# A change to a kernel

A Trainium2 kernel in Tile for eight cores. Each change is traced through the code before it is run; then its result is given, and at the end why.

## The inputs

From the reference program:

~~~python
D_MODEL = 1024
BATCH = 1
SEQ = 1024
DEPTH = 1
D_MIX = D_MODEL
RET_WIDTH = D_MIX // 2
RET_HEADS = 4
RET_HEAD_DIM = RET_WIDTH // RET_HEADS
RET_CHUNK = 128
ROPE_BASE = 10000.0
SSM_WIDTH = D_MIX - RET_WIDTH
SSM_GROUP = 16
SSM_GROUPS = SSM_WIDTH // SSM_GROUP
SSM_STATE = 64
DT_MIN = 1e-3
DT_MAX = 1e-1
D_FF = 4 * D_MODEL
NORM_EPS = 1e-6
IN_COLS = 4 * RET_WIDTH + SSM_WIDTH
kernel_name = "hymba_retnet_s5_sandwich_block"
_first_inputs = setup_float32
~~~

The reference program's inputs, by name, type and shape, before any split over the cores:

~~~text
x: bfloat16 [1, 1024, 1024]
norm_mix_pre: bfloat16 [1, 1024]
norm_mix_post: bfloat16 [1, 1024]
w_in: bfloat16 [1, 1024, 2560]
ret_gn_gain: bfloat16 [1, 512]
ssm_lambda_re: bfloat16 [1, 32, 64]
ssm_lambda_im: bfloat16 [1, 32, 64]
ssm_log_dt: bfloat16 [1, 32]
ssm_b_re: bfloat16 [1, 32, 64, 16]
ssm_b_im: bfloat16 [1, 32, 64, 16]
ssm_c_re: bfloat16 [1, 32, 16, 64]
ssm_c_im: bfloat16 [1, 32, 16, 64]
ssm_d: bfloat16 [1, 512]
w_glu: bfloat16 [1, 512, 1024]
w_out: bfloat16 [1, 1024, 1024]
norm_mlp_pre: bfloat16 [1, 1024]
norm_mlp_post: bfloat16 [1, 1024]
w_ff1: bfloat16 [1, 1024, 4096]
w_ff2: bfloat16 [1, 4096, 1024]
~~~

## The kernel

This version passes the check below.

~~~python
import math
import ml_dtypes
import numpy as np
from concourse import bass, mybir
from concourse.masks import make_identity
from concourse.kernels.custom_comms.operand import DstId, remote_transfer
from concourse.libnrt import (
    TRN2_NUM_CORES_PER_NODE,
    PhysicalAddress,
    get_dma_mask_from_physical,
    logical_to_physical_core_id,
)
NODE = TRN2_NUM_CORES_PER_NODE
G8 = [list(range(8))]
BF = mybir.dt.bfloat16
F32 = mybir.dt.float32
ALU = mybir.AluOpType
ACTF = mybir.ActivationFunctionType
EPS = 1e-6
H = 4
NB = 64
NM = 9 + NB + 1
TWO_PI = 2.0 * math.pi
SIN_PI = 3.1415925
MAGIC = 12582912.0
QUAD = ("core_b", "hbm")
HP = ((0, 2), (2, 4), (4, 8))
GLUF = 2.0
def input_shard_spec():
    return {
        "x": (None, "core_a", None),
        "ret_gn_gain": (None, QUAD),
        "ssm_lambda_re": (None, QUAD, None),
        "ssm_lambda_im": (None, QUAD, None),
        "ssm_log_dt": (None, QUAD),
        "ssm_b_re": (None, QUAD, None, None),
        "ssm_b_im": (None, QUAD, None, None),
        "ssm_c_re": (None, QUAD, None, None),
        "ssm_c_im": (None, QUAD, None, None),
        "ssm_d": (None, QUAD),
        "w_ff1": (None, None, QUAD),
        "w_ff2": (None, QUAD, None),
    }
def _core_constants():
    lg = np.log(1.0 - np.exp(np.linspace(math.log(1.0 / 32), math.log(1.0 / 512), H)))
    i = np.arange(128, dtype=np.float64)
    half = 64
    inv = 10000.0 ** (-np.arange(half, dtype=np.float32) / half)
    pos = np.arange(1024, dtype=np.float32)[:, None] * inv[None, :].astype(np.float32)
    rope = np.stack([np.cos(pos), np.sin(pos)], axis=1)
    rope = rope.reshape(2, 4, 128, 2, 64).transpose(0, 2, 1, 3, 4)
    out = np.zeros((8, 128, 140), np.float32)
    for r in range(8):
        h = r % 4
        mask = np.where(i[None, :] >= i[:, None], np.exp(-(i[:, None] + 1) * lg[h]), 0.0)
        out[r, :, 0:128] = mask * 128 ** -0.5
        out[r, :, 132] = np.exp((i + 1) * lg[h])
        for n in range(4):
            out[r, :, 128 + n] = np.exp((511 - 128 * n - i) * lg[h]) * 128 ** -0.5
            out[r, :, 133 + n] = np.exp(128 * n * lg[h])
        for n in range(3):
            out[r, :, 137 + n] = np.exp(-128 * (3 - n) * lg[h])
    return out, np.ascontiguousarray(rope).astype(ml_dtypes.bfloat16)
def _shared_constants():
    p = np.arange(128)
    mean4 = (p[:, None] % 32 == p[None, :] % 32) / 1024.0
    sel = p[:, None] % 32 == np.arange(32)[None, :]
    return np.concatenate([mean4, sel], axis=1).astype(np.float32)
def _arms(tc):
    for arm in tc.SwitchCoreId([mybir.EngineType.Pool], n=2 * NODE):
        rank = arm.logical % 8
        base = arm.logical - rank
        phys = [
            logical_to_physical_core_id(base + r, arm.node_id_4 & 1, trn_type="TRN2")
            for r in range(8)
        ]
        yield arm, rank, phys
def _masks(me, targets, per):
    taken, out = 0, []
    for t in targets:
        free = get_dma_mask_from_physical(me, t) & ~taken
        mine = [e for e in range(16) if free >> e & 1][:per]
        assert len(mine) == per
        m = sum(1 << e for e in mine)
        taken |= m
        out.append(m)
    return out
def _send(tcc, me, targets, per, sem, srcs, dsts):
    masks = _masks(me, targets, per)
    tr = []
    for t, m, s, d in zip(targets, masks, srcs, dsts):
        pa = PhysicalAddress.from_phys(t)
        tr.append(remote_transfer(dst_ids=[DstId(rid=pa.rid, pnc=pa.pnc)], dma_engine_mask=m,
                                  remote_sem=sem.sem, src=s, dst=d))
    tcc.remote_dma_fused(tr)
def kernel(tc, ins, outs):
    nc = tc.nc
    V, S, P, T = nc.vector, nc.scalar, nc.gpsimd, nc.tensor
    out = outs[0]
    c_core, c_rope = _core_constants()
    corec = nc.inline_tensor(c_core, name="corec")
    ropec = nc.inline_tensor(c_rope, name="ropec")
    multc = nc.inline_tensor(np.stack([np.broadcast_to(512 * q + 8 * np.arange(NB + 1), (128, NB + 1)) for q in range(2)]).astype(np.float32), name="multc")
    sharedc = nc.inline_tensor(_shared_constants(), name="sharedc")
    with tc.sbuf_pool(name="main", bufs=1) as mp:
        pse = tc.psum_pool(name="ps", bufs=1)
        psp, nbank = pse.__enter__(), 4
        ep = tc.sbuf_pool(name="early", bufs=1)
        sb = ep.__enter__()
        def st(shape, dt, name):
            return sb.tile(shape, dt, name=name)
        def mt_(shape, dt, name):
            return mp.tile(shape, dt, name=name)
        def ps(shape, dt, name):
            return psp.tile(shape, dt, name=name, tag="bank", bufs=nbank)
        def bank4(name):
            return psp.tile([128, 4, 512], F32, name=name, tag="quad", bufs=1)
        def dep(dma, gate):
            tc.add_manual_dep(dma.ins, gate.ins.name, mybir.DependencyInfo(mybir.DependencyClass.Sync, mybir.DependencyReason.DATA))
        man = tc.manual_schedule(engines={mybir.EngineType.PE, mybir.EngineType.Activation, mybir.EngineType.DVE, mybir.EngineType.Pool,
                                          mybir.EngineType.SP})
        man.__enter__()
        zero1 = st([128, 1], F32, "zero1")
        V.memset(zero1[:], 0.0)
        warm = mt_([128, 512], BF, "warm")
        V.memset(warm[:], 1.0)
        ones = mt_([128, 128], BF, "ones")
        V.memset(ones[:], 1.0)
        par = st([128, 3, 4], BF, "par")
        dum = st([128, 2], F32, "dum")
        S.activation(out=dum[:, 0:1], in_=zero1[:], func=ACTF.Exp)
        for h2 in range(2):
            sl = slice(64 * h2, 64 * h2 + 64)
            S.dma_start(out=par[sl, 2], in_=ins["ssm_log_dt"][0].rearrange("(a b) -> b a", b=2)[h2].partition_broadcast(64))
        S.dma_start(out=par[:, 0], in_=ins["ssm_lambda_re"][0].rearrange("(a b) p -> (b p) a", b=2))
        S.dma_start(out=par[:, 1], in_=ins["ssm_lambda_im"][0].rearrange("(a b) p -> (b p) a", b=2))
        pida = nc.scalar.partition_id()
        jqa = pida % 4
        identf = mt_([128, 128], F32, "identf")
        make_identity(nc, identf[:])
        identf = identf[:]
        ident = mt_([128, 128], BF, "ident")
        V.tensor_copy(out=ident[:], in_=identf)
        xT = st([128, 8, 512], BF, "xT")
        for h2 in range(2):
            nc.sync.dma_start_transpose(out=xT[:, 4 * h2:4 * h2 + 4], in_=ins["x"][0, :, 512 * h2:512 * h2 + 512])
        pid = nc.sync.partition_id()
        jq = pid % 4
        wsrc = ins["w_in"][0].rearrange("(kt p) (b h c) -> p kt b h c", p=128, b=5, h=4)
        def wslice(b, jq):
            return wsrc[:, :, b, bass.ds(jq, 1), :].rearrange("p k h c -> p k (h c)")
        wu = st([128, 8, 128], BF, "wu")
        wkv = st([128, 2, 8, 128], BF, "wkv")
        nc.sync.dma_start(out=wkv[:, 0], in_=wslice(1, jq))
        nc.sync.dma_start(out=wkv[:, 1], in_=wslice(2, jq))
        gr = st([8, 2, 128], BF, "gr")
        P.dma_start(out=gr[:, 0], in_=ins["norm_mix_pre"][0].rearrange("(k p) -> k p", p=128))
        P.dma_start(out=gr[:, 1], in_=ins["norm_mlp_pre"][0].rearrange("(k p) -> k p", p=128))
        mtt = st([128, NM], F32, "mtt")
        P.iota(mtt[:, 0:9], pattern=[[1, 9]], base=0, channel_multiplier=0, allow_small_or_imprecise_dtypes=True)
        mt = mtt[:]
        S.dma_start(out=mtt[:, 9:NM], in_=multc[bass.ds(pida // 4, 1)].rearrange("q p n -> (q p) n"))
        bri = st([128, 2, 4, 16], BF, "bri")
        P.dma_start(out=bri[:, 0], in_=ins["ssm_b_re"][0].rearrange("(a b) p c -> (b p) a c", b=2))
        P.dma_start(out=bri[:, 1], in_=ins["ssm_b_im"][0].rearrange("(a b) p c -> (b p) a c", b=2))
        cn = st([128, 2, 2, 64], BF, "cn")
        P.dma_start(out=cn[:, 0, 0], in_=ins["ssm_c_re"][0].rearrange("g c p -> (g c) p"))
        P.dma_start(out=cn[:, 1, 0], in_=ins["ssm_c_im"][0].rearrange("g c p -> (g c) p"))
        dsk = st([128, 1], BF, "dsk")
        shct = mt_([128, 160], F32, "shct")
        nc.sync.dma_start(out=shct[:], in_=sharedc[:, :])
        cct = mt_([128, 140], F32, "cct")
        nc.sync.dma_start(out=cct[:], in_=corec[bass.ds(pid, 1), :, :].rearrange("r p f -> (r p) f"))
        rope = st([128, 4, 2, 64], BF, "rope")
        nc.sync.dma_start(out=rope[:], in_=ropec[bass.ds(pid // 4, 1)].rearrange("q p n t c -> (q p) n t c"))
        wqg = st([128, 2, 8, 128], BF, "wqg")
        nc.sync.dma_start(out=wqg[:, 0], in_=wslice(0, jq))
        nc.sync.dma_start(out=wqg[:, 1], in_=wslice(3, jq))
        gng = st([128, 1], BF, "gng")
        gnf = st([128, 1], F32, "gnf")
        nc.sync.dma_start(out=gng[:], in_=ins["ret_gn_gain"][0].rearrange("(c o) -> c o", o=1))
        nc.sync.dma_start(out=dsk[:], in_=ins["ssm_d"][0].rearrange("(c o) -> c o", o=1))
        wg = mt_([128, 4, 1024], BF, "wg")
        wo = mt_([128, 8, 1024], BF, "wo")
        w1 = mt_([128, 8, 1024], BF, "w1")
        def rows(t, name, q):
            return nc.sync.dma_start(out=t[:, 2 * q:2 * q + 2], in_=ins[name][0, 256 * q:256 * q + 256].rearrange("(k p) c -> p k c", p=128))
        rows(wg, "w_glu", 0)
        rows(wg, "w_glu", 1)
        xo = mt_([128, 1024], BF, "xo")
        nc.sync.dma_start(out=xo[:], in_=ins["x"][0, bass.ds(jq * 128, 128), :])
        gpost = mt_([128, 1024], BF, "gpost")
        nc.sync.dma_start(out=gpost[:], in_=ins["norm_mix_post"][0].partition_broadcast(128))
        gpl = mt_([128, 256], BF, "gpl")
        gsrc = ins["norm_mlp_post"][0].rearrange("(b f) -> b f", b=4).unsqueeze(1).to_broadcast([4, 32, 256])
        nc.sync.dma_start(out=gpl[:], in_=gsrc)
        def warmup(n, wps=None):
            wps = ps([128, 512], F32, "wps")[:] if wps is None else wps
            for _ in range(n):
                T.matmul(wps, lhsT=ones[:], rhs=warm[:], start=True, stop=True)
        warmup(6)
        Bx = st([128, 2, 8, 128], BF, "Bx")
        Cx = st([128, 2, 9, 4, 32], BF, "Cx")
        V.memset(Bx[:], 0.0)
        V.memset(Cx[:], 0.0)
        nhalf = mt_([128, 4], F32, "nhalf")
        P.memset(nhalf[:], -0.5)
        inb = mt_([128, 128], F32, "inb")
        P.memset(inb[:], 0.0)
        ins0 = mt_([128, 8], F32, "ins0")
        P.memset(ins0[:], 0.0)
        W = st([128, 2, 4, NB + 1], F32, "W")
        P.memset(W[:, :, :, 0], 0.0)
        mean4 = shct[:, 0:128]
        msg = st([128, 128], F32, "msg")
        msgs = st([128, 8], F32, "msgs")
        ym = mt_([128, 2, 4, 128], BF, "ym")
        hA = [mt_([128, 4, k1 - k0, 128], BF, "hA%d" % k0) for k0, k1 in HP]
        pr = mt_([128, 4, 4, 256], BF, "pr")
        fin = mt_([128, 4, 2, 4, 256], BF, "fin")
        x1l = mt_([128, 4, 256], BF, "x1l")
        e4l = mt_([128, 4], F32, "e4l")
        gT_ps = ps([128, 2, 8], BF, "gT_ps")
        for q in range(2):
            T.transpose(out=gT_ps[:, q], in_=gr[:, q], identity=ident[0:8, 0:8])
        gT = mt_([128, 2, 8], F32, "gT")
        V.tensor_copy(out=gT[:], in_=gT_ps[:])
        xg = st([128, 8, 512], BF, "xg")
        def gain(k):
            if k in (1, 3, 7):
                S.activation(out=xg[:, k], in_=xT[:, k], func=ACTF.Copy, scale=gT[:, 0, k:k + 1])
            else:
                V.tensor_scalar(out=xg[:, k], in0=xT[:, k], scalar1=gT[:, 0, k:k + 1], scalar2=None, op0=ALU.mult)
        dt = st([128, 4], F32, "dt")
        S.activation(out=dt[:], in_=par[:, 2], func=ACTF.Exp)
        S.dma_start(out=wu[:], in_=wslice(4, jqa))
        gain(1)
        gain(0)
        pp = st([128, 16], F32, "pp")
        pa, pb, plr, pli = (pp[:, 4 * q:4 * q + 4] for q in range(4))
        V.tensor_scalar(out=plr, in0=par[:, 0], scalar1=-1e-4, scalar2=None, op0=ALU.min)
        V.tensor_copy(out=pli, in_=par[:, 1])
        V.tensor_tensor(out=pa, in0=plr, in1=dt[:], op=ALU.mult)
        V.scalar_tensor_tensor(out=pb, in0=pli, scalar=1.0 / TWO_PI, in1=dt[:], op0=ALU.mult, op1=ALU.mult)
        ea = st([128, 4, 9], F32, "ea")
        V.tensor_tensor(out=ea[:], in0=pa.unsqueeze(2).to_broadcast([128, 4, 9]), in1=mt[:, 0:9].unsqueeze(1).to_broadcast([128, 4, 9]), op=ALU.mult)
        S.activation(out=ea[:], in_=ea[:], func=ACTF.Exp)
        S.activation(out=dum[:, 1:2], in_=ea[:, 0, 0:1], func=ACTF.Sin)
        gram = [ps([128, 128], F32, "gram")[:] for _ in range(4)]
        puq = bank4("puq")
        for kh in range(2):
            for n in range(4):
                for k in range(4 * kh, 4 * kh + 4):
                    xn = xT[:, k, 128 * n:128 * n + 128]
                    T.matmul(gram[n], lhsT=xn, rhs=xn, start=(k == 0), stop=(k == 7))
            warmup(3, puq[:, 0])
        f = st([128, 4, 4], F32, "f")
        P.tensor_tensor(out=f[:, 0], in0=plr, in1=plr, op=ALU.mult)
        P.tensor_tensor(out=f[:, 1], in0=pli, in1=pli, op=ALU.mult)
        P.tensor_tensor(out=f[:, 0], in0=f[:, 0], in1=f[:, 1], op=ALU.add)
        D0 = st([128, 2, 4, NB + 1], F32, "D0")
        P.memset(D0[:], 0.0)
        def wrap_ops(t, k, act=False):
            turns = [
                lambda: S.activation(out=k, in_=t, func=ACTF.Copy, bias=MAGIC),
                lambda: S.activation(out=k, in_=k, func=ACTF.Copy, bias=-MAGIC),
            ] if act else [
                lambda: V.tensor_scalar(out=k, in0=t, scalar1=MAGIC, scalar2=MAGIC, op0=ALU.add, op1=ALU.subtract),
            ]
            return turns + [lambda: V.tensor_tensor(out=t, in0=t, in1=k, op=ALU.subtract)]
        def table_ops(m0, m1, name):
            n = m1 - m0
            th = st([128, 4, n], F32, "th" + name)
            thk = st([128, 4, n], F32, "thk" + name)
            sn = st([128, 4, n], F32, "sn" + name)
            cs = st([128, 4, n], F32, "cs" + name)
            def angles():
                if name == "b":
                    for g in range(4):
                        S.activation(out=th[:, g], in_=mt[:, m0:m1], func=ACTF.Copy, scale=pb[:, g:g + 1])
                else:
                    V.tensor_tensor(out=th[:], in0=pb.unsqueeze(2).to_broadcast([128, 4, n]),
                                    in1=mt[:, m0:m1].unsqueeze(1).to_broadcast([128, 4, n]), op=ALU.mult)
            ops = [angles] + wrap_ops(th[:], thk[:])
            def sine():
                S.activation(out=sn[:], in_=th[:], func=ACTF.Sin, scale=2 * SIN_PI)
            def sines():
                S.activation(out=cs[:], in_=th[:], func=ACTF.Sin, scale=SIN_PI)
                if name != "b":
                    sine()
            def cos0():
                if name == "b":
                    S.activation(out=cs[:], in_=cs[:], func=ACTF.Square)
                else:
                    V.tensor_tensor(out=cs[:], in0=cs[:], in1=cs[:], op=ALU.mult)
            def cos1():
                V.tensor_scalar(out=cs[:], in0=cs[:], scalar1=-2.0, scalar2=1.0, op0=ALU.mult, op1=ALU.add)
            return cs, sn, ops, sines, cos0, cos1, sine
        rk = st([128, 4], F32, "rk")
        ra = wrap_ops(pb, rk[:])
        cs9, sn9, ops9, sines9, cos90, cos91, _ = table_ops(0, 9, "9")
        csb, snb, opsb, sinesb, cosb0, cosb1, sinb = table_ops(9, NM, "b")
        for a_ in ra:
            a_()
        ops9[0]()
        V.reciprocal(out=f[:, 1], in_=f[:, 0])
        ops9[1]()
        ops9[2]()
        sines9()
        gain(3)
        lp = st([128, 3, 4, 9], F32, "lp")
        P.tensor_tensor(out=f[:, 2], in0=plr, in1=f[:, 1], op=ALU.mult)
        P.tensor_tensor(out=f[:, 3], in0=pli, in1=f[:, 1], op=ALU.mult)
        ib = st([128, 4, 4, 16], F32, "ib")
        irb = f[:, 2].unsqueeze(2).to_broadcast([128, 4, 16])
        iib = f[:, 3].unsqueeze(2).to_broadcast([128, 4, 16])
        P.tensor_tensor(out=ib[:, 0], in0=bri[:, 0], in1=irb, op=ALU.mult)
        P.tensor_tensor(out=ib[:, 2], in0=bri[:, 1], in1=iib, op=ALU.mult)
        P.tensor_tensor(out=ib[:, 1], in0=bri[:, 1], in1=irb, op=ALU.mult)
        P.tensor_tensor(out=ib[:, 3], in0=bri[:, 0], in1=iib, op=ALU.mult)
        P.tensor_tensor(out=ib[:, 0], in0=ib[:, 0], in1=ib[:, 2], op=ALU.add)
        P.tensor_tensor(out=ib[:, 1], in0=ib[:, 1], in1=ib[:, 3], op=ALU.subtract)
        for k in (2, 4, 6, 5, 7):
            gain(k)
        for ri in range(2):
            S.copy(out=cn[:, ri, 1], in_=cn[:, ri, 0])
        cos90()
        V.tensor_tensor(out=lp[:, 1], in0=ea[:], in1=sn9[:], op=ALU.mult)
        cos91()
        V.tensor_tensor(out=lp[:, 0], in0=ea[:], in1=cs9[:], op=ALU.mult)
        dk = st([128, 2, 4, 8], F32, "dk")
        V.tensor_tensor(out=dk[:], in0=lp[:, 0:2, :, 1:9], in1=lp[:, 0:2, :, 0:8], op=ALU.subtract)
        def kb(t, n, k0=0):
            return t[:, :, k0:k0 + n].rearrange("p g k -> p k g").unsqueeze(3).to_broadcast([128, n, 4, 16])
        def cb(t, n):
            return t.unsqueeze(1).to_broadcast([128, n, 4, 16])
        bt = st([128, 4, 8, 4, 16], F32, "bt")
        P.tensor_tensor(out=bt[:, 0], in0=kb(dk[:, 0], 8), in1=cb(ib[:, 0], 8), op=ALU.mult)
        ssn = st([128, 4], F32, "ssn")
        gj = st([128, 128], BF, "gj")
        rn = st([128, 4], F32, "rn")
        for n in range(4):
            V.tensor_tensor_reduce(out=gj[:], in0=gram[n], in1=identf, scale=1.0 / 1024, scalar=EPS, op0=ALU.mult, op1=ALU.add,
                                   accum_out=ssn[:, n:n + 1])
        P.tensor_tensor(out=bt[:, 2], in0=kb(dk[:, 0], 8), in1=cb(ib[:, 1], 8), op=ALU.mult)
        P.tensor_tensor(out=rn[:], in0=ssn[:], in1=nhalf[:], op=ALU.pow)
        opsb[0]()
        V.tensor_tensor(out=bt[:, 1], in0=kb(dk[:, 1], 8), in1=cb(ib[:, 1], 8), op=ALU.mult)
        V.tensor_tensor(out=bt[:, 3], in0=kb(dk[:, 1], 8), in1=cb(ib[:, 0], 8), op=ALU.mult)
        rq = st([128, 4], F32, "rq")
        rz = st([128, 4], F32, "rz")
        rq2 = st([128, 4], F32, "rq2")
        Bv = Bx[:].rearrange("p r k (g b c) -> p r k g b c", g=4, b=2)
        for h2 in range(2):
            sl = slice(64 * h2, 64 * h2 + 64)
            V.tensor_tensor(out=Bv[sl, 0, :, :, h2, :], in0=bt[sl, 0], in1=bt[sl, 1], op=ALU.subtract)
        for h2 in range(2):
            (P if h2 else V).tensor_tensor(out=Bv[slice(64 * h2, 64 * h2 + 64), 1, :, :, h2, :], in0=bt[slice(64 * h2, 64 * h2 + 64), 2], in1=bt[slice(64 * h2, 64 * h2 + 64), 3], op=ALU.add)
        ccx = tc.collective(replica_groups=G8, sems=17,
                            shared_outs=[inb[:], ins0[:], ym[:], *[t[:] for t in hA], pr[:], fin[:], x1l[:], e4l[:]])
        cc = ccx.__enter__()
        s_mss, s_msr, s_yr, s_ys, s_x1, *s_rest = cc.sems
        s_h, s_part, s_fin = s_rest[:3], s_rest[3:8], s_rest[8:]
        pu = [puq[:, n, 0:128] for n in range(4)]
        un = st([128, 4, 128], BF, "un")
        for k in (0, 1, 2, 4, 6, 5, 3, 7):
            for n in range(4):
                T.matmul(pu[n], lhsT=xg[:, k, 128 * n:128 * n + 128], rhs=wu[:, k], start=(k == 0), stop=(k == 7))
        hs = [slice(64 * h2, 64 * h2 + 64) for h2 in range(2)]
        for n in range(4):
            S.activation(out=un[:, n], in_=pu[n], func=ACTF.Copy, scale=rn[:, n:n + 1])
        def proj(dst, w, ns):
            for n in ns:
                for k in range(8):
                    T.matmul(dst[:, n], lhsT=xg[:, k, 128 * n:128 * n + 128], rhs=w[:, k], start=(k == 0), stop=(k == 7))
        BT = st([128, 2, 8, 128], BF, "BT")
        uT = st([128, 512], BF, "uT")
        u3 = uT[:].rearrange("p (n t) -> p n t", t=8)
        def pv_part(ri):
            for t in range(8):
                for g in range(4):
                    sl = slice(32 * g, 32 * g + 32)
                    T.matmul(pvq[:, g, NB * ri:NB * ri + NB], lhsT=BT[sl, ri, 7 - t], rhs=u3[sl, :, t], start=(t == 0), stop=(t == 7),
                             tile_position=(32 * g, 0))
        xkv = st([128, 4, 2, 64], BF, "xkv")
        vn = st([128, 4, 128], BF, "vn")
        vz = st([128, 4, 128], BF, "vz")
        kr = st([128, 4, 2, 64], BF, "kr")
        ta = st([128, 4, 2, 64], BF, "ta")
        tb_ = st([128, 4, 2, 64], BF, "tb_")
        def rotate(src, dst):
            V.tensor_tensor(out=ta[:], in0=src[:], in1=rope[:, :, 0:1].to_broadcast([128, 4, 2, 64]), op=ALU.mult)
            V.tensor_tensor(out=tb_[:], in0=src[:], in1=rope[:, :, 1:2].to_broadcast([128, 4, 2, 64]), op=ALU.mult)
            V.tensor_tensor(out=dst[:, :, 0], in0=ta[:, :, 0], in1=tb_[:, :, 1], op=ALU.subtract)
            V.tensor_tensor(out=dst[:, :, 1], in0=ta[:, :, 1], in1=tb_[:, :, 0], op=ALU.add)
        def flip(src, dst):
            fl = ps([128, 4, 128], BF, "fl")
            for n in range(4):
                T.transpose(out=fl[:, n], in_=src[:, n].rearrange("p a c -> p (a c)"), identity=ident[:])
            S.copy(out=dst[:], in_=fl[:])
        xq = st([128, 4, 2, 64], BF, "xq")
        qr = st([128, 4, 2, 64], BF, "qr")
        sg = st([128, 4, 128], BF, "sg")
        qT = st([128, 4, 128], BF, "qT")
        kT = st([128, 4, 128], BF, "kT")
        ct_ps = ps([128, 2, 128], BF, "ct_ps")
        uT_ps = psp.tile([128, 4, 1024], BF, name="uq", tag="quad", bufs=1)[:, 0, 0:512].rearrange("p (a b) -> p a b", a=4)
        bp0 = ps([128, 8, 128], BF, "bp")
        for ri in range(2):
            T.transpose(out=ct_ps[:, ri], in_=cn[:, ri].rearrange("p d s -> p (d s)"), identity=ident[:])
        cst = st([128, 2, 4, 16], F32, "cst")
        for h2 in range(2):
            for ri in range(2):
                S.copy(out=cst[hs[h2], ri], in_=ct_ps[hs[h2], ri].rearrange("p (g b c) -> p g b c", g=4, b=2)[:, :, h2, :])
        pk = ps([128, 4, 128], F32, "pk")
        proj(pk, wkv[:, 0], (0, 1))
        for k in range(8):
            T.transpose(out=bp0[:, k], in_=Bx[:, 0, k], identity=ident[:])
        for n in range(4):
            T.transpose(out=uT_ps[:, n], in_=un[:, n], identity=ident[:])
        S.copy(out=uT[:], in_=uT_ps.rearrange("p a b -> p (a b)"))
        bp = [ps([128, 4, 128], BF, "bp") for _ in range(2)]
        for k in range(8):
            T.transpose(out=bp[k // 4][:, k % 4], in_=Bx[:, 1, k], identity=ident[:])
        opsb[1]()
        opsb[2]()
        V.tensor_copy(out=BT[:, 0], in_=bp0[:])
        V.tensor_copy(out=BT[:, 1, 0:4], in_=bp[0][:])
        S.copy(out=BT[:, 1, 4:8], in_=bp[1][:])
        sinb()
        sinesb()
        cosb0()
        for h2 in range(2):
            for ri in range(2):
                S.activation(out=Cx[hs[h2], ri, 0, :, 16 * h2:16 * h2 + 16], in_=cst[hs[h2], ri], func=ACTF.Copy, scale=1.0 - 2 * ri)
        rzz = st([128, 4], F32, "rzz")
        P.tensor_tensor(out=rz[:], in0=rn[:], in1=rn[:], op=ALU.mult)
        P.tensor_tensor(out=rzz[:], in0=rz[:], in1=cct[:, 128:132], op=ALU.mult)
        ctm = st([128, 4, 8, 4, 16], F32, "ctm")
        P.tensor_scalar(out=lp[:, 2], in0=lp[:, 1], scalar1=-1.0, scalar2=None, op0=ALU.mult)
        P.tensor_tensor(out=ctm[:, 0], in0=kb(lp[:, 0], 8, 1), in1=cb(cst[:, 0], 8), op=ALU.mult)
        P.tensor_tensor(out=ctm[:, 1], in0=kb(lp[:, 1], 8, 1), in1=cb(cst[:, 1], 8), op=ALU.mult)
        P.tensor_tensor(out=ctm[:, 2], in0=kb(lp[:, 2], 8, 1), in1=cb(cst[:, 0], 8), op=ALU.mult)
        P.tensor_tensor(out=ctm[:, 3], in0=kb(lp[:, 0], 8, 1), in1=cb(cst[:, 1], 8), op=ALU.mult)
        def cx_part(ri, h2):
            P.tensor_tensor(out=Cx[hs[h2], ri, 1:9, :, 16 * h2:16 * h2 + 16], in0=ctm[hs[h2], 2 * ri], in1=ctm[hs[h2], 2 * ri + 1], op=ALU.subtract)
        cx_part(0, 0)
        for ri in range(2):
            for h2 in range(2):
                if (ri, h2) != (0, 0):
                    cx_part(ri, h2)
        pvq = bank4("pvq")
        proj(pk, wkv[:, 0], (2,))
        pv_part(0)
        pv_part(1)
        proj(pk, wkv[:, 0], (3,))
        pv = pvq[:, :, 0:2 * NB].rearrange("p g (r n) -> p r g n", r=2)
        Kb = st([128, 8, 32], BF, "Kb")
        pvv = ps([128, 4, 128], F32, "pvv")
        proj(pvv, wkv[:, 1], (0, 1, 2, 3))
        kp = ps([128, 8, 32], F32, "kp")
        for l in range(8):
            for ri in range(2):
                for g in range(4):
                    T.matmul(kp[32 * g:32 * g + 32, l], lhsT=Bx[:, ri, l, 32 * g:32 * g + 32], rhs=Cx[:, ri, 0, g], start=(ri == 0), stop=(ri == 1),
                             tile_position=(0, 32 * g))
        S.copy(out=xkv[:].rearrange("p n a c -> p n (a c)"), in_=pk[:])
        S.copy(out=D0[:, :, :, 1:NB + 1], in_=ea[:, :, 8:9].unsqueeze(1).to_broadcast([128, 2, 4, NB]))
        S.activation(out=dum[:, 0:1], in_=xkv[:, 0, 0, 0:1], func=ACTF.Gelu_apprx_tanh)
        m1 = sb.tile([128, 2, 4, NB], F32, name="m1", tag="A1")
        m2 = sb.tile([128, 2, 4, NB], F32, name="m2", tag="A2")
        for r in (1, 0):
            V.tensor_tensor(out=m2[:, r], in0=snb[:, :, 1:1 + NB], in1=pv[:, r], op=ALU.mult)
        cosb1()
        for r in range(2):
            V.tensor_tensor(out=m1[:, r], in0=csb[:, :, 1:1 + NB], in1=pv[:, r], op=ALU.mult)
        V.tensor_tensor(out=W[:, 0, :, 1:], in0=m1[:, 0], in1=m2[:, 1], op=ALU.add)
        V.tensor_tensor(out=W[:, 1, :, 1:], in0=m1[:, 1], in1=m2[:, 0], op=ALU.subtract)
        Z = st([128, 2, 4, NB + 1], F32, "Z")
        def scan():
            V.tensor_tensor_scan(out=Z[:].rearrange("p a b c -> p (a b c)"), data0=D0[:].rearrange("p a b c -> p (a b c)"),
                                 data1=W[:].rearrange("p a b c -> p (a b c)"), initial=0.0, op0=ALU.mult, op1=ALU.add)
        scan()
        gate = V.tensor_copy(out=msgs[:].rearrange("p (a b) -> p a b", a=2), in_=Z[:, :, :, NB])
        dep(rows(wo, "w_out", 2), gate)
        rows(wo, "w_out", 3)
        for arm, rank, phys in _arms(tc):
            if rank < 4:
                _send(cc, phys[rank], [phys[rank + 4]], 8, s_mss, [msgs[:]], [ins0[:]])
            else:
                cc.wait_inc(s_mss, 8, acquire=[ins0[:]])
        for n in range(4):
            S.activation(out=vz[:, n], in_=pvv[:, n], func=ACTF.Copy, scale=rzz[:, n:n + 1])
        pq = ps([128, 4, 128], F32, "pq")
        proj(pq, wqg[:, 0], (0, 1, 2, 3))
        S.copy(out=Kb[:], in_=kp[:])
        for n in range(4):
            S.activation(out=vn[:, n], in_=pvv[:, n], func=ACTF.Copy, scale=rz[:, n:n + 1])
        S.copy(out=xq[:].rearrange("p n a c -> p n (a c)"), in_=pq[:])
        rotate(xkv, kr)
        V.scalar_tensor_tensor(out=Kb[:, 0], in0=shct[:, 128:160], scalar=dsk[:], in1=Kb[:, 0], op0=ALU.mult, op1=ALU.add)
        flip(kr, kT)
        V.tensor_copy(out=W[:, :, :, 0], in_=ins0[:].rearrange("p (a b) -> p a b", a=2))
        scan()
        pse.__exit__(None, None, None)
        psl = tc.psum_pool(name="psl", bufs=1, reuse_waits="tile")
        psp, nbank = psl.__enter__(), 8
        sS = ps([128, 4, 128], F32, "sS")
        for n in range(4):
            for m in range(n + 1):
                T.matmul(sS[:, n], lhsT=kr[:, m].rearrange("p a c -> p (a c)"), rhs=vz[:, m], start=(m == 0), stop=(m == n))
        gate = S.copy(out=msg[:], in_=sS[:, 3])
        dep(rows(wo, "w_out", 0), gate)
        d1 = sb.tile([128, 2, 4, NB], F32, name="d1", tag="A1")
        d2 = sb.tile([128, 2, 4, NB], F32, name="d2", tag="A2")
        sbt = st([128, 2, 4, NB], BF, "sbt")
        rh = st([128, 4], F32, "rh")
        rg = st([128, 4], F32, "rg")
        P.tensor_tensor(out=d2[:, 1], in0=snb[:, :, 0:NB], in1=Z[:, 1, :, 0:NB], op=ALU.mult)
        for arm, rank, phys in _arms(tc):
            if rank < 4:
                _send(cc, phys[rank], [phys[rank + 4]], 8, s_msr, [msg[:]], [inb[:]])
            else:
                cc.wait_inc(s_msr, 8, acquire=[inb[:]])
        Rb = st([128, 3, 128], BF, "Rb")
        Ri = st([128, 4, 128], BF, "Ri")
        for n in range(3):
            S.activation(out=Rb[:, n], in_=sS[:, n], func=ACTF.Copy, scale=cct[:, 137 + n:138 + n])
        pY = ps([128, NB, 8], F32, "pY")
        for l in range(8):
            for g in range(4):
                sl = slice(32 * g, 32 * g + 32)
                T.matmul(pY[sl, :, l:8], lhsT=Kb[sl, l], rhs=u3[sl, :, 0:8 - l], start=(l == 0), stop=False, tile_position=(32 * g, 32 * g))
        P.tensor_scalar(out=gnf[:], in0=gng[:], scalar1=GLUF, scalar2=None, op0=ALU.mult)
        P.tensor_scalar(out=rh[:], in0=rn[:], scalar1=0.5, scalar2=None, op0=ALU.mult)
        P.tensor_tensor(out=rq[:], in0=rn[:], in1=cct[:, 132:133].to_broadcast([128, 4]), op=ALU.mult)
        P.tensor_tensor(out=rq2[:], in0=rq[:], in1=rq[:], op=ALU.mult)
        P.tensor_tensor(out=rg[:], in0=rq[:], in1=rh[:], op=ALU.mult)
        P.tensor_tensor(out=Ri[:], in0=inb[:].unsqueeze(1).to_broadcast([128, 4, 128]), in1=cct[:, 133:137].unsqueeze(2).to_broadcast([128, 4, 128]), op=ALU.mult)
        rotate(xq, qr)
        flip(qr, qT)
        pg = [ps([128, 2, 128], F32, "pg") for _ in range(2)]
        th_ = st([128, 4, 128], BF, "th_")
        def gate_rows(ns):
            for n in ns:
                for k in range(8):
                    T.matmul(pg[n // 2][:, n % 2], lhsT=xg[:, k, 128 * n:128 * n + 128], rhs=wqg[:, 1, k], start=(k == 0), stop=(k == 7))
        def gate_act(h2):
            for n in (2 * h2, 2 * h2 + 1):
                S.activation(out=th_[:, n], in_=pg[h2][:, n % 2], func=ACTF.Tanh, scale=rh[:, n:n + 1])
        def gate_mul(h2):
            V.scalar_tensor_tensor(out=sg[:, 2 * h2:2 * h2 + 2], in0=th_[:, 2 * h2:2 * h2 + 2], scalar=1.0, in1=pg[h2][:], op0=ALU.add, op1=ALU.mult)
        gate_rows((0,))
        sT_ps = ps([128, 4, 128], F32, "sT_ps")
        for n in range(4):
            T.matmul(sT_ps[:, n], lhsT=kT[:, n], rhs=qT[:, n], start=True, stop=True)
        gate_rows((1,))
        gate_act(0)
        V.tensor_tensor(out=d1[:], in0=csb[:, :, 0:NB].unsqueeze(1).to_broadcast([128, 2, 4, NB]), in1=Z[:, :, :, 0:NB], op=ALU.mult)
        V.tensor_tensor(out=d2[:, 0], in0=snb[:, :, 0:NB], in1=Z[:, 0, :, 0:NB], op=ALU.mult)
        V.tensor_tensor(out=sbt[:, 1], in0=d1[:, 1], in1=d2[:, 0], op=ALU.add)
        V.tensor_tensor(out=sbt[:, 0], in0=d1[:, 0], in1=d2[:, 1], op=ALU.subtract)
        for t in range(8):
            for ri in range(2):
                for g in range(4):
                    T.matmul(pY[32 * g:32 * g + 32, :, t], lhsT=Cx[:, ri, t + 1, g], rhs=sbt[:, ri, g], start=False,
                             stop=(t == 7 and ri == 1), tile_position=(0, 32 * g))
        sT = st([128, 4, 128], BF, "sT")
        V.tensor_tensor(out=sT[:], in0=sT_ps[:], in1=cct[:, 0:128].unsqueeze(1).to_broadcast([128, 4, 128]), op=ALU.mult)
        ysT = st([128, 4, 128], BF, "ysT")
        gate = S.activation(out=ysT[:].rearrange("p a b -> p (a b)"), in_=pY[:].rearrange("p n t -> p (n t)"), func=ACTF.Gelu_apprx_tanh)
        yp = ps([128, 4, 128], F32, "yp")
        for n in range(4):
            T.matmul(yp[:, n], lhsT=sT[:, n], rhs=vn[:, n], start=True, stop=False)
            if n:
                T.matmul(yp[:, n], lhsT=qT[:, n], rhs=Rb[:, n - 1], start=False, stop=False)
            T.matmul(yp[:, n], lhsT=qT[:, n], rhs=Ri[:, n], start=False, stop=True)
        gate_rows((2, 3))
        gate_act(1)
        gate_mul(0)
        d = rows(wo, "w_out", 1)
        dep(d, gate)
        rows(w1, "w_ff1", 0)
        for arm, rank, phys in _arms(tc):
            q, j = rank // 4, rank % 4
            _send(cc, phys[rank], phys[4 * q:4 * q + 4], 4, s_ys, [ysT[:, t] for t in range(4)], [ym[:, 1, j]] * 4)
        cc.wait_inc(s_ys, 16, acquire=[ym[:, 1]])
        bst = st([128, 4, 6], F32, "bst")
        mv = st([128, 4, 2], F32, "mv")
        for n in range(4):
            V.bn_stats(out=bst[:, n], in_=yp[:, n])
        for n in range(4):
            V.bn_aggr(out=mv[:, n], in_=bst[:, n])
        gs_ = st([128, 4], F32, "gs_")
        V.tensor_tensor(out=gs_[:], in0=mv[:, :, 1], in1=rq2[:], op=ALU.mult)
        V.tensor_scalar(out=gs_[:], in0=gs_[:], scalar1=EPS, scalar2=None, op0=ALU.add)
        P.tensor_tensor(out=gs_[:], in0=gs_[:], in1=nhalf[:], op=ALU.pow)
        P.tensor_tensor(out=gs_[:], in0=gs_[:], in1=rg[:], op=ALU.mult)
        gate_mul(1)
        yn = st([128, 4, 128], BF, "yn")
        dg = st([128, 4, 128], BF, "dg")
        yrT_ps = ps([128, 4, 128], F32, "yrT_ps")
        yrT = st([128, 4, 128], BF, "yrT")
        for n in range(4):
            V.scalar_tensor_tensor(out=yn[:, n], in0=yp[:, n], scalar=mv[:, n, 0:1], in1=sg[:, n], op0=ALU.subtract, op1=ALU.mult)
        tb = st([128, 4, 128], F32, "tb")
        yg = mt_([128, 4, 128], BF, "yg")
        for h2 in range(2):
            bs = (2 * h2, 2 * h2 + 1)
            pb_ = ps([128, 2, 128], F32, "pb_")
            pa_ = ps([128, 2, 128], F32, "pa_")
            for dst, c in ((pb_, 512), (pa_, 0)):
                for b in bs:
                    for i in range(4):
                        T.matmul(dst[:, b % 2], lhsT=wg[:, i, c + 128 * b:c + 128 * b + 128], rhs=ym[:, 1, i], start=(i == 0), stop=(i == 3))
            sl = slice(2 * h2, 2 * h2 + 2)
            if h2 == 1:
                for n in range(2):
                    V.tensor_scalar(out=dg[:, 2 + n], in0=ident[:], scalar1=gs_[:, 2 + n:3 + n], scalar2=None, op0=ALU.mult)
                for n in range(2):
                    S.activation(out=dg[:, n], in_=ident[:], func=ACTF.Copy, scale=gs_[:, n:n + 1])
            S.activation(out=tb[:, sl], in_=pb_[:], func=ACTF.Tanh, scale=0.5)
            V.scalar_tensor_tensor(out=yg[:, sl], in0=tb[:, sl], scalar=1.0, in1=pa_[:], op0=ALU.add, op1=ALU.mult)
        for n in range(4):
            T.matmul(yrT_ps[:, n], lhsT=yn[:, n], rhs=dg[:, n], start=True, stop=True)
        for _ in range(4):
            ps([128, 512], F32, "skip")
        mxc = ((0, 512), (512, 768), (768, 1024))
        mx = [ps([128, c1 - c0], F32, "mx") for c0, c1 in mxc]
        gate = S.activation(out=yrT[:], in_=yrT_ps[:], func=ACTF.Copy, scale=gnf[:])
        for q in range(1, 4):
            d = rows(w1, "w_ff1", q)
            if q == 1:
                dep(d, gate)
        for arm, rank, phys in _arms(tc):
            q, j = rank // 4, rank % 4
            _send(cc, phys[rank], phys[4 * q:4 * q + 4], 4, s_yr, [yrT[:, t] for t in range(4)], [ym[:, 0, j]] * 4)
        cc.wait_inc(s_yr, 16, acquire=[ym[:, 0]])
        ep.__exit__(None, None, None)
        lpool = tc.sbuf_pool(name="late", bufs=1, reuse_waits="tile")
        sb = lpool.__enter__()
        w2 = st([128, 8, 1024], BF, "w2")
        for i in range(2):
            for m_, (c0, c1) in zip(mx, mxc):
                T.matmul(m_[:], lhsT=yg[:, i], rhs=wo[:, 4 + i, c0:c1], start=(i == 0), stop=False)
        for i in range(2, 4):
            for m_, (c0, c1) in zip(mx, mxc):
                T.matmul(m_[:], lhsT=yg[:, i], rhs=wo[:, 4 + i, c0:c1], start=(i == 0), stop=False)
        for m_, (c0, c1) in zip(mx, mxc):
            for i in range(4):
                T.matmul(m_[:], lhsT=ym[:, 0, i], rhs=wo[:, i, c0:c1], start=False, stop=(i == 3))
        warmup(8)
        junk = st([128, 2, 512], BF, "junk")
        ss = st([128, 4], F32, "ss")
        rm = st([128, 1], F32, "rm")
        S.activation(out=junk[:, 0], in_=mx[0][:], func=ACTF.Square, scale=1.0 / 32, accum_out=ss[:, 0:1])
        for h2 in range(2):
            S.activation(out=junk[:, 1, 0:256], in_=mx[1 + h2][:], func=ACTF.Square, scale=1.0 / 32, accum_out=ss[:, 1 + h2:2 + h2])
        V.scalar_tensor_tensor(out=ss[:, 0:1], in0=ss[:, 0:1], scalar=EPS * GLUF ** 2, in1=ss[:, 1:2], op0=ALU.add, op1=ALU.add)
        V.tensor_tensor(out=rm[:], in0=ss[:, 2:3], in1=ss[:, 0:1], op=ALU.add)
        P.tensor_tensor(out=rm[:], in0=rm[:], in1=nhalf[:, 0:1], op=ALU.pow)
        x1 = st([128, 1024], BF, "x1")
        mb = st([128, 2, 512], BF, "mb")
        hT = st([128, 8, 128], BF, "hT")
        for h2 in range(2):
            S.activation(out=mb[:, 1, 256 * h2:256 * h2 + 256], in_=mx[1 + h2][:], func=ACTF.Copy, scale=rm[:])
        def x1_part(h2):
            sl = slice(256 * h2, 256 * h2 + 256)
            V.scalar_tensor_tensor(out=mb[:, 0, sl], in0=mx[0][:, sl], scalar=rm[:], in1=gpost[:, sl], op0=ALU.mult, op1=ALU.mult)
            V.tensor_tensor(out=x1[:, sl], in0=mb[:, 0, sl], in1=xo[:, sl], op=ALU.add)
        def h_piece(pc):
            k0, k1 = HP[pc]
            hp = [ps([128, 2, 128], BF, "hp") for _ in range(2)]
            for k in range(k0, k1):
                T.transpose(out=hp[k % 2][:, (k - k0) // 2], in_=x1[:, 128 * k:128 * k + 128], identity=ident[:])
            for k in range(k0, k1):
                g = gT[:, 1, k:k + 1]
                if k % 2:
                    S.activation(out=hT[:, k], in_=hp[1][:, (k - k0) // 2], func=ACTF.Copy, scale=g)
                else:
                    V.tensor_scalar(out=hT[:, k], in0=hp[0][:, (k - k0) // 2], scalar1=g, scalar2=None, op0=ALU.mult)
            for arm, rank, phys in _arms(tc):
                q, j = rank // 4, rank % 4
                _send(cc, phys[rank], phys[4 * q:4 * q + 4], 4, s_h[pc], [hT[:, k0:k1]] * 4, [hA[pc][:, j]] * 4)
            cc.wait_inc(s_h[pc], 16, acquire=[hA[pc][:]])
        x1_part(0)
        V.tensor_tensor(out=mb[:, 1], in0=mb[:, 1], in1=gpost[:, 512:1024], op=ALU.mult)
        h_piece(0)
        warmup(3)
        x1_part(1)
        V.tensor_tensor(out=x1[:, 512:1024], in0=mb[:, 1], in1=xo[:, 512:1024], op=ALU.add)
        h_piece(1)
        h_piece(2)
        warmup(2)
        def mlp_input_norm():
            for hh in range(2):
                S.activation(out=junk[:, hh], in_=x1[:, 512 * hh:512 * hh + 512], func=ACTF.Square, accum_out=ss[:, 2 + hh:3 + hh])
            e4 = st([128, 4], F32, "e4")
            V.tensor_tensor(out=e4[:, 0:1], in0=ss[:, 2:3], in1=ss[:, 3:4], op=ALU.add)
            V.tensor_scalar(out=e4[:, 0:1], in0=e4[:, 0:1], scalar1=1.0 / 1024, scalar2=EPS, op0=ALU.mult, op1=ALU.add)
            V.tensor_scalar(out=e4[:, 1:2], in0=e4[:, 0:1], scalar1=e4[:, 0:1], scalar2=EPS, op0=ALU.mult, op1=ALU.mult)
            for arm, rank, phys in _arms(tc):
                q, j = rank // 4, rank % 4
                quad = phys[4 * q:4 * q + 4]
                _send(cc, phys[rank], [t for t in quad for _ in range(4)], 1, s_x1,
                      [x1[32 * t:32 * t + 32, 256 * b:256 * b + 256] for t in range(4) for b in range(4)],
                      [x1l[32 * b:32 * b + 32, j] for _ in range(4) for b in range(4)])
                _send(cc, phys[rank], [t for t in quad for _ in range(4)], 1, s_x1,
                      [e4[32 * t:32 * t + 32, 1:2] for t in range(4) for _ in range(4)],
                      [e4l[32 * b:32 * b + 32, j:j + 1] for _ in range(4) for b in range(4)])
            cc.wait_inc(s_x1, 32, acquire=[x1l[:], e4l[:]])
            gate = V.tensor_copy(out=ss[0:1, 0:1], in_=hA[2][0:1, 0, 0, 0:1])
            for q in range(4):
                d = rows(w2, "w_ff2", q)
                if q == 0:
                    dep(d, gate)
        aT = st([128, 8, 512], BF, "aT")
        pf = [ps([128, 512], F32, "pf")[:] for _ in range(8)]
        for pc, (k0, k1) in enumerate(HP):
            for ft in range(8):
                if (pc, ft) == (0, 2):
                    mlp_input_norm()
                for k in range(k0, k1):
                    T.matmul(pf[ft], lhsT=w1[:, k, 128 * ft:128 * ft + 128], rhs=hA[pc][:, :, k - k0], start=(k == 0), stop=(k == 7))
                if k1 == 8:
                    rl = sb.tile([128, 512], F32, name="rl", tag="rl", bufs=3)
                    S.activation(out=rl[:], in_=pf[ft], func=ACTF.Relu)
                    V.tensor_tensor(out=aT[:, ft], in0=rl[:], in1=pf[ft], op=ALU.mult)
        part = st([128, 4, 1024], BF, "part")
        fo = st([128, 4, 256], BF, "fo")
        last = []
        def ffn2(t, hh, mid=None):
            pm = [ps([128, 512 // (hh + 1)], F32, "pm") for _ in range(hh + 1)]
            w = 512 // len(pm)
            for ft in range(8):
                for c, p in enumerate(pm):
                    c0 = 512 * hh + w * c
                    T.matmul(p[:], lhsT=aT[:, ft, 128 * t:128 * t + 128], rhs=w2[:, ft, c0:c0 + w], start=(ft == 0), stop=(ft == 7))
                if mid:
                    mid(ft)
            if hh:
                last.append(V.tensor_copy(out=part[:, t, 512:768], in_=pm[0][:]))
                S.copy(out=part[:, t, 768:1024], in_=pm[1][:])
            else:
                S.copy(out=part[:, t, 0:512], in_=pm[0][:])
        def exchange(t, hh):
            bs = (2 * hh, 2 * hh + 1)
            for arm, rank, phys in _arms(tc):
                q, j = rank // 4, rank % 4
                _send(cc, phys[rank], [phys[4 * q + r] for r in range(4) for _ in bs], 2, s_part[t],
                      [part[32 * r:32 * r + 32, t, 256 * b:256 * b + 256] for r in range(4) for b in bs],
                      [pr[32 * b:32 * b + 32, t, j] for _ in range(4) for b in bs])
            if hh:
                cc.wait_inc(s_part[t], 32, acquire=[pr[:, t]])
        fst = {}
        def total(t):
            s2 = sb.tile([128, 2], F32, name="s2", tag="s2", bufs=2)
            om = sb.tile([128, 256], F32, name="om", tag="om", bufs=2)
            if t == 3:
                sm = ps([128, 256], F32, "sm")
                for r in range(4):
                    T.matmul(sm[:], lhsT=ident[:], rhs=pr[:, t, r], start=(r == 0), stop=(r == 3))
            else:
                sq = sb.tile([128, 2, 256], F32, name="sq", tag="sq", bufs=2)
                sm = sb.tile([128, 256], F32, name="sm_", tag="sm_", bufs=2)
                V.tensor_tensor(out=sq[:], in0=pr[:, t, 0:2], in1=pr[:, t, 2:4], op=ALU.add)
                V.tensor_tensor(out=sm[:], in0=sq[:, 0], in1=sq[:, 1], op=ALU.add)
            S.activation(out=junk[:, 0, 0:256], in_=sm[:], func=ACTF.Square, accum_out=s2[:, 0:1])
            V.tensor_tensor(out=om[:], in0=sm[:], in1=gpl[:], op=ALU.mult)
            fst[t] = (s2, om)
        def scale(t):
            s2, om = fst[t]
            ms = ps([128, 1], F32, "ms")
            T.matmul(ms[:], lhsT=mean4, rhs=s2[:, 0:1], start=True, stop=True)
            V.tensor_tensor(out=s2[:, 1:2], in0=ms[:], in1=e4l[:, t:t + 1], op=ALU.add)
            P.tensor_tensor(out=s2[:, 1:2], in0=s2[:, 1:2], in1=nhalf[:, 0:1], op=ALU.pow)
        def finish(t):
            s2, om = fst[t]
            V.scalar_tensor_tensor(out=fo[:, t], in0=om[:], scalar=s2[:, 1:2], in1=x1l[:, t], op0=ALU.mult, op1=ALU.add)
        def deliver(t):
            for arm, rank, phys in _arms(tc):
                q, j = rank // 4, rank % 4
                if rank:
                    _send(cc, phys[rank], [phys[0]] * 4, 2, s_fin[t], [fo[32 * b:32 * b + 32, t] for b in range(4)],
                          [fin[32 * j:32 * j + 32, t, q, b] for b in range(4)])
            for b in range(4):
                if b % 2:
                    S.copy(out=fin[0:32, t, 0, b], in_=fo[32 * b:32 * b + 32, t])
                else:
                    V.tensor_copy(out=fin[0:32, t, 0, b], in_=fo[32 * b:32 * b + 32, t])
        def at6(t):
            def at(ft):
                if ft == 6:
                    scale(t)
            return at
        for t in range(4):
            ffn2(t, 0)
            if t:
                total(t - 1)
            exchange(t, 0)
            ffn2(t, 1, at6(t - 1) if t else None)
            exchange(t, 1)
            if t:
                finish(t - 1)
                deliver(t - 1)
        warmup(6)
        total(3)
        scale(3)
        finish(3)
        deliver(3)
        for arm, rank, phys in _arms(tc):
            if rank == 0:
                for t in range(4):
                    cc.wait_inc(s_fin[t], 56, acquire=[fin[:, t]])
        od = out[0].rearrange("(q t p) c -> t p q c", q=2, t=4)
        pids = nc.sync.partition_id()
        with tc.If(pids == 0):
            for t in range(4):
                d = nc.sync.dma_start(out=od[t], in_=fin[:, t].rearrange("p q b f -> p q (b f)"))
                if t < 2:
                    dep(d, last[t + 2])
        man.__exit__(None, None, None)
        ccx.__exit__(None, None, None)
        psl.__exit__(None, None, None)
        lpool.__exit__(None, None, None)
~~~

## The check

Each version is built for the chip and then run in the instruction-level simulator with its race detector on. The run must end, and the outputs must be finite and agree with the reference within bounds. A version can fail by a data race, a semaphore race, a deadlock, NaN or inf, wrong values, a read of memory that it has not written, or a refusal by the build. The simulator fills memory that was never written with NaN and refuses most reads of bytes that still belong to an earlier tile. Tile gives a tile its slot at its first write; tiles of one tag take their slots in the order in which the code first writes them, while other ready work may be reordered; a deadlock over slots is found when the kernel is built.

## Change 1, to the kernel above

~~~diff
--- before.py
+++ after.py
@@ -360,7 +360,7 @@
                             shared_outs=[inb[:], ins0[:], ym[:], *[t[:] for t in hA], pr[:], fin[:], x1l[:], e4l[:]])
         cc = ccx.__enter__()
         s_mss, s_msr, s_yr, s_ys, s_x1, *s_rest = cc.sems
-        s_h, s_part, s_fin = s_rest[:3], s_rest[3:8], s_rest[8:]
+        s_h, s_part, s_far, s_fin = s_rest[:3], s_rest[3:7], s_rest[7], s_rest[8:]
         pu = [puq[:, n, 0:128] for n in range(4)]
         un = st([128, 4, 128], BF, "un")
         for k in (0, 1, 2, 4, 6, 5, 3, 7):
@@ -771,9 +771,9 @@
         def scale(t):
             s2, om = fst[t]
             ms = ps([128, 1], F32, "ms")
-            T.matmul(ms[:], lhsT=mean4, rhs=s2[:, 0:1], start=True, stop=True)
-            V.tensor_tensor(out=s2[:, 1:2], in0=ms[:], in1=e4l[:, t:t + 1], op=ALU.add)
-            P.tensor_tensor(out=s2[:, 1:2], in0=s2[:, 1:2], in1=nhalf[:, 0:1], op=ALU.pow)
+            T.matmul(ms[:], lhsT=identf, rhs=e4l[:, t:t + 1], start=True, stop=False)
+            T.matmul(ms[:], lhsT=mean4, rhs=s2[:, 0:1], start=False, stop=True)
+            P.tensor_tensor(out=s2[:, 1:2], in0=ms[:], in1=nhalf[:, 0:1], op=ALU.pow)
         def finish(t):
             s2, om = fst[t]
             V.scalar_tensor_tensor(out=fo[:, t], in0=om[:], scalar=s2[:, 1:2], in1=x1l[:, t], op0=ALU.mult, op1=ALU.add)
@@ -781,7 +781,7 @@
             for arm, rank, phys in _arms(tc):
                 q, j = rank // 4, rank % 4
                 if rank:
-                    _send(cc, phys[rank], [phys[0]] * 4, 2, s_fin[t], [fo[32 * b:32 * b + 32, t] for b in range(4)],
+                    _send(cc, phys[rank], [phys[0]] * 4, 2, s_far if t == 3 and q else s_fin[t], [fo[32 * b:32 * b + 32, t] for b in range(4)],
                           [fin[32 * j:32 * j + 32, t, q, b] for b in range(4)])
             for b in range(4):
                 if b % 2:
@@ -810,13 +810,17 @@
         deliver(3)
         for arm, rank, phys in _arms(tc):
             if rank == 0:
-                for t in range(4):
+                for t in range(3):
                     cc.wait_inc(s_fin[t], 56, acquire=[fin[:, t]])
+                cc.wait_inc(s_fin[3], 24, acquire=[fin[:, 3, 0]])
+                cc.wait_inc(s_far, 32, acquire=[fin[:, 3, 1]])
         od = out[0].rearrange("(q t p) c -> t p q c", q=2, t=4)
         pids = nc.sync.partition_id()
         with tc.If(pids == 0):
             for t in range(4):
-                d = nc.sync.dma_start(out=od[t], in_=fin[:, t].rearrange("p q b f -> p q (b f)"))
+                for qs in ((0, 1), (1, 2)) if t == 3 else ((0, 2),):
+                    sl = slice(*qs)
+                    d = nc.sync.dma_start(out=od[t][:, sl], in_=fin[:, t, sl].rearrange("p q b f -> p q (b f)"))
                 if t < 2:
                     dep(d, last[t + 2])
         man.__exit__(None, None, None)
~~~

### Trace

1. The hunks, in order.
 - Hunk 1 re-splits `s_rest`: `s_part` becomes `s_rest[3:7]`, `s_far` is `s_rest[7]`, and `s_fin` stays `s_rest[8:]`.
 - Hunk 2 rewrites `scale(t)`: two matmuls go into the one-column PSUM tile `ms` (tag "bank"), the VectorE add is removed, and the `P` pow takes `in0=ms[:]`.
 - Hunk 3, in `deliver`, makes the sends for t = 3 from ranks with q = 1 raise `s_far`.
 - Hunk 4 splits rank 0's wait for t = 3 into 24 on `s_fin[3]` and 32 on `s_far`, and splits the output DMA for t = 3 into q = 0 and q = 1.

2. Semaphore split. `sems=17`, and `s_mss, s_msr, s_yr, s_ys, s_x1, *s_rest` takes five, so `s_rest` holds 12, indices 0 to 11. `s_h` takes 0, 1, 2. `s_part` now takes 3, 4, 5, 6, which is four. `s_far` is 7, and `s_fin` is 8 to 11, four. Does anything use a fifth `s_part`? `exchange(t, hh)` uses `s_part[t]` with t from `for t in range(4)`, so the highest index is 3, which is `s_rest[6]`. Index 7 was in the old `s_part` slice but no line named it. `s_far` therefore has no other user.

3. Counts on `s_fin` and `s_far`. `deliver` calls `_send(..., [phys[0]] * 4, 2, ...)`: four targets, two DMA engines each, so one sender raises the semaphore by 8. This agrees with the old constant, since seven senders (ranks 1 to 7) give 56. For t = 0, 1, 2 the condition `t == 3 and q` is false, so `s_fin[t]` still reaches 56. For t = 3, ranks 1, 2, 3 have q = 0 and raise `s_fin[3]` by 3 × 8 = 24. Ranks 4 to 7 have q = 1 and raise `s_far` by 4 × 8 = 32. Both waits equal the full sum, so no partial set of increments can satisfy either.
 - Precedence: `s_far if t == 3 and q else s_fin[t]` is one argument, read as `s_far if (t == 3 and q) else s_fin[t]`. q comes from the `rank // 4` of the arm, so the choice is made per arm at build. This is as needed.

4. Destination bytes under the two waits. A sender writes `fin[32 * j:32 * j + 32, t, q, b]`. Senders with q = 0 write `fin[32:128, 3, 0]`, covered by `acquire=[fin[:, 3, 0]]`. Senders with q = 1 write `fin[0:128, 3, 1]`, covered by `acquire=[fin[:, 3, 1]]`. Partitions 0 to 31 of q = 0 on rank 0 come from the local `S.copy` / `V.tensor_copy` into `fin[0:32, t, 0, b]`, ordinary tracked writes. Every byte of `fin[:, 3]` has a writer and a wait.

5. Output DMA. `od = ... rearrange("(q t p) c -> t p q c", q=2, t=4)`, so `od[t]` is [p=128, q=2, c=1024] and `od[t][:, sl]` is [128, 1, 1024]. The source `fin[:, t, sl]` is [128, 1, 4, 256], rearranged to "p q (b f)" = [128, 1, 1024]. Shapes agree.
 - Trips: t = 0, 1, 2 run the inner loop once with sl = 0:2, the old transfer. t = 3 runs it with 0:1 and then 1:2. The two destinations are disjoint rows of `out`.
 - `dep(d, last[t + 2])` is under `t < 2`, where the inner loop makes exactly one `d`, so the gate attaches to the same DMA as before. `last` has four entries, so indices 2 and 3 exist. The inner name `sl` is not read later.

6. The two matmuls in `scale`. Is the sum right? `identf` was rebound by `identf = identf[:]`, an F32 [128, 128] identity from pool `mp`, which is still open this late. Identity transposed times `e4l[:, t:t + 1]` gives that column, and `mean4` adds the mean of `s2[:, 0:1]` across partitions that are equal modulo 32. The result is the old `ms + e4l`.
 - Shapes: lhsT [128, 128], rhs [128, 1], out [128, 1]. All are F32, as the `mean4` product already was.
 - Flags: `start=True, stop=False`, then `start=False, stop=True`. The first clears the bits of this bank, and the second adds where the first set them. `ms` has its own bank slot, so the group shares the bank with no other open group. Other `ffn2` matmuls may lie around it, but they go to the `pm` tiles, in other banks.

7. The moved read of `e4l`. It was read by VectorE and is now read by TensorE. `e4l` is written by remote sends, and `cc.wait_inc(s_x1, 32, acquire=[x1l[:], e4l[:]])` stands in `mlp_input_norm`, called at `(pc, ft) == (0, 2)`, before any `ffn2` and thus before the first `scale(0)` at `ffn2(1, 1, at6(0))`. Per sender, the second `_send` covers `e4l[32 * b:32 * b + 32, j:j + 1]` for b = 0 to 3, so four senders fill all four columns on 128 partitions. The bytes exist. TensorE can read SBUF, so this operand is legal.

8. The pow line: `P.tensor_tensor(out=s2[:, 1:2], in0=ms[:], in1=nhalf[:, 0:1], op=ALU.pow)`. Which engine and memory are these? `V, S, P, T = nc.vector, nc.scalar, nc.gpsimd, nc.tensor`, so `P` is GpSimd. `ms = ps([128, 1], F32, "ms")` draws from `psp`, and by now `psp = psl.__enter__()` with `psl = tc.psum_pool(...)`, so `ms` is PSUM.
 - The old code had VectorE bring `ms` into `s2[:, 1:2]` in SBUF, and only then did `P` read `s2[:, 1:2]`. The removed VectorE add was also the evacuation from PSUM.
 - The Trainium skill's PSUM page states that GpSimd cannot touch PSUM for read or write, and that a GpSimd op with a PSUM operand fails the compiler back end's verifier.
 - Could the call be routed elsewhere? It is written on `nc.gpsimd` explicitly, not `nc.any`, so no engine is chosen for it.

9. Cross-check of the other `P` compute ops, to see whether the kernel relies on PSUM being reachable anywhere. `rn` reads `ssn` and `nhalf`. `rz` and `rzz` read `rn` and `cct`. `ctm` reads `lp` and `cst`, the latter copied out of `ct_ps` by ScalarE. `Ri` reads `inb` and `cct`. The half of the `Bv` adds on `P` reads `bt`. `gs_` and `rm` are SBUF tiles. None takes a tile from `ps` or `bank4`, so the new line is the only one of its kind.

10. Weighing. The semaphore re-split, the counts 24 and 32, the split DMA and the accumulation into `ms` all close. The pow on GpSimd reading `ms` from PSUM is illegal on every schedule and for every t, and it is visible from the instruction's engine and operand alone, before any run. The forecast is that the build refuses the kernel at the `in0=ms[:]` operand of the `P.tensor_tensor` in `scale`.

Verdict before the run: the build refuses it (chance of passing: 3 in 100).

### Result

The version was refused by the build.

~~~text
ValueError: I-4364 (InstTensorTensor): ins[0], tensor 'ms_4361', is in PSUM, which the Pool engine (nc.gpsimd) cannot read or write, and the compiler refuses it. Issue this instruction on nc.vector or nc.scalar, or give it a tensor in SBUF
~~~

## Trying a fix

Step 8 of the trace found this fault: `ms_4361` is the PSUM tile `ms` of `scale`, and `ins[0]` is the `in0=ms[:]` of the pow on `nc.gpsimd`. The repair restores only the VectorE evacuation into `s2[:, 1:2]`; both matmuls stay.

~~~diff
--- before.py
+++ after.py
@@ -774,5 +774,6 @@
             T.matmul(ms[:], lhsT=identf, rhs=e4l[:, t:t + 1], start=True, stop=False)
             T.matmul(ms[:], lhsT=mean4, rhs=s2[:, 0:1], start=False, stop=True)
-            P.tensor_tensor(out=s2[:, 1:2], in0=ms[:], in1=nhalf[:, 0:1], op=ALU.pow)
+            V.tensor_copy(out=s2[:, 1:2], in_=ms[:])
+            P.tensor_tensor(out=s2[:, 1:2], in0=s2[:, 1:2], in1=nhalf[:, 0:1], op=ALU.pow)
         def finish(t):
             s2, om = fst[t]
~~~

VectorE may read PSUM, and the pow then has the SBUF operands of the passing kernel. No tile or slot is added. What remains is what the refusal may have hidden: the two-matmul group, TensorE waiting for `e4l`, and the 24 and 32 counts with the split DMA. The group sums correctly, `e4l` is sent before any `scale`, and both counts are full totals, so a pass is likely. Chance of passing: 90 in 100.

The patched version passed the check.

The run confirms that moving `ms` into SBUF on VectorE before the pow cures the fault; the patched version was not run on a chip. The identity matmul, the `s_far` split and the divided output DMA passed together, none tested alone. Given up is the saving of a VectorE instruction per `scale`: a copy stands where the add stood. ScalarE, which may read PSUM, could make that copy with `S.copy`.

## Why change 1 failed

The rule comes from the message and agrees with the Trainium skill's PSUM page: GpSimd cannot read or write PSUM. Before the change, `V.tensor_tensor(out=s2[:, 1:2], in0=ms[:], in1=e4l[:, t:t + 1], op=ALU.add)` protected the pow, because its output was in SBUF.

On a chip. The build refuses this version, so no program exists and nothing reaches a chip.

The trace in hindsight. The forecast was right. Step 8 decided it, and step 9 holds too: no other compute instruction on `P` reads PSUM.

Step 6 is false where it says that `mean4` "adds the mean of `s2[:, 0:1]` across partitions that are equal modulo 32". The code divides by 1024: the four partitions' values are summed and scaled by 1/1024, where their mean would divide by 4. The conclusion that the sum equals the old one stands.

The other numbers recount: 8 per sender, 56, 24 and 32. The patched version keeps the accumulation into `ms`, the `s_far` split and the divided output DMA, and it passed with all three.

To carry over. When a VectorE or ScalarE instruction that reads a PSUM tile is folded into a matmul, check whether it was also the copy into SBUF that a later GpSimd instruction depends on, because GpSimd cannot read PSUM.
